# Modulated block: two gated feed-forward layers around a sequence mixer, float32

A Trainium2 kernel in Tile, and a series of changes to it. Each change is traced through the code, then its result is given.

Each feed-forward layer runs as seven block products per factor: `Gate.load` forms a weight operand and splits it into high and low parts in a ring page, `prod` adds three matmuls per block into a PSUM bank, and `step` combines the seven results in `t2` tiles. The order of products is a list, `self.steps`; loads run ahead of it by `depth`, and queued work in `todo` is run from `pump` between matmuls. Input pages for the products come from `Factors`, head weights are preloaded into `fx` pages, and finished tiles are stored to DRAM for the second matrix in `Out`. A generator, `background`, is advanced by `tick` and fills the modulation values. Semaphores are generated by the framework; what the code fixes is the order of first writes within each tag and the number of slots, twelve for `t2` and `fx`, four for each PSUM tag.

## The inputs

The reference program's inputs, by name, type and shape:

~~~text
x: float32 [1, 1024, 1024]
c: float32 [1, 1024]
ctx: float32 [1, 256, 1024]
c_ctx: float32 [1024]
w_ada: float32 [1, 1024, 9216]
b_ada: float32 [1, 9216]
g_ffn1: float32 [1, 1024]
w_ffn1_in: float32 [1, 1024, 5632]
w_ffn1_out: float32 [1, 2816, 1024]
g_mix: float32 [1, 1024]
w_in: float32 [1, 1024, 8208]
b_gates: float32 [1, 16]
conv_qk_w: float32 [1, 3, 2048]
conv_qk_b: float32 [1, 2048]
g_head: float32 [1, 1024]
g_sgu: float32 [1, 1024]
w_s: float32 [1, 4, 128, 128]
b_s: float32 [1, 4, 128]
w_branch_a: float32 [1, 1024, 1024]
w_branch_b: float32 [1, 1024, 1024]
w_out: float32 [1, 1024, 1024]
g_ffn2: float32 [1, 1024]
w_ffn2_in: float32 [1, 1024, 5632]
w_ffn2_out: float32 [1, 2816, 1024]
g_final: float32 [1024]
~~~

## The kernel

This version passes the check below. Parts that the changes do not touch are left out, as marked.

~~~python
from collections import deque
from contextlib import ExitStack
import numpy as np
import concourse.bass as bass
import concourse.tile as tile
from concourse import mybir
F32 = mybir.dt.float32
F32R = mybir.dt.float32r
I32 = mybir.dt.int32
AF = mybir.ActivationFunctionType
ALU = mybir.AluOpType
PSUM = bass.MemoryType.PSUM
DRAM = bass.MemoryType.DRAM
D = 1024
SEQ = 1024
CTX = 256
DFF = 2816
NH = 4
HD = 256
NKT = D // 128
NF = DFF // 128
EPS = 1e-6
BIG = 1e30
NFP = NF // 2
VEC = {}
# ... lines 26 to 32 left out
NVEC = _o
COST = lambda f: getattr(f, 'cost', 512)
MODG = lambda d: d % 2 == 0
PSEQ = (1, 7, 2, 4, 5, 6, 3)
RSEQ = (1, 2, 7, 4, 6, 5, 3)
# ... lines 38 to 42 left out
def _build(ctx, tc, nc, a, out):
    V, S, G, T = nc.vector, nc.scalar, nc.gpsimd, nc.tensor
    def pool(name, **kw):
        return ctx.enter_context(tc.tile_pool(name=name, bufs=1, reuse_waits="tile", **kw))
# ... lines 47 to 51 left out
    hsp = dr.tile([2, NKT, 128, 512], F32, name="hsp")
    ybsp, yasp, osp, gasp, gbsp, mbsp = (dr.tile([2, NKT, 128, 512], F32, name=n)
                                         for n in ("ybsp", "yasp", "osp", "gasp", "gbsp", "mbsp"))
    ksp, qsp, vsp, vnsp = (dr.tile([8, 128, 1024], F32, name=n) for n in ("ksp", "qsp", "vsp", "vnsp"))
    kcsp = dr.tile([8, 128, 256], F32, name="kcsp")
    vcsp = dr.tile([2, 128, 1024], F32, name="vcsp")
    scr = dr.tile([2, 64, 2, 128], F32, name="scr")
    srow = dr.tile([2, NH, 2, 8, 128], F32, name="srow")
    vec = cp.tile([128, NVEC], F32, name="vec")
    nc.sync.dma_start(vec, a["vec"])
    cst = cp.tile([128, 5, 128], F32, name="cst")
# ... lines 63 to 65 left out
    ones = cp.tile([128, 128], F32, name="ones")
    G.memset(ones, 1.0)
    epst = cp.tile([128, 1], F32, name="epst")
# ... lines 69 to 75 left out
    def t2(name, dt=F32, shape=(128, 512)):
        return tp.tile(list(shape), dt, name=name, tag="t2", bufs=12)
    def mm_ps(name):
        return ps.tile([128, 512], F32, name=name, tag="mm", bufs=4)
    def sm_ps(name):
        return ps.tile([128, 512], F32, name=name, tag="sm", bufs=4)
    class Weights:
        def __init__(self, order, name):
            self.c = ExitStack()
            self.pool = self.c.enter_context(tc.tile_pool(name=name, bufs=1, reuse_waits="tile"))
            self.order = deque(order)
            self.ready = deque()
            self.held = 0
            self.n = 0
        def load(self):
            n, i, w = self.order.popleft()
            src = a[n][i]
            if self.n % 4 < 2:
                raw = self.pool.tile([128, w], F32, name="raw", tag="raw", bufs=2)
            else:
                raw = hnp.tile([128, w], F32, name="raw", tag="pg1", bufs=8)
            self.n += 1
            nc.sync.dma_start(raw, src)
            hl = self.pool.tile([128, 2, w], F32R, name="hl", tag="hl", bufs=3)
            split(hl, raw)
            self.ready.append((n, i, hl))
            self.held += 1
        def take(self, n, i):
            if not self.ready:
                self.load()
            n_, i_, hl = self.ready.popleft()
            assert (n, i) == (n_, i_)
            return hl
# ... lines 109 to 112 left out
    def split(hl, src):
        S.copy(hl[:, 0, :], src)
        V.tensor_sub(hl[:, 1, :], src, hl[:, 0, :].bitcast(F32))
    todo = deque()
    def nop():
        pass
    def it(f, *args):
        return lambda: f(*args)
    def slow(fn, *args, cost=1024):
        f = it(fn, *args)
        f.cost = cost
        todo.append(f)
    credit = [0]
    def pump(w):
        credit[0] = min(credit[0] + w, 512) if todo else 0
        while todo and credit[0] >= 512:
            f = todo.popleft()
            credit[0] -= COST(f)
            f()
    def flush():
        while todo:
            todo.popleft()()
    def mm3(pt, terms, first=True):
        n = len(terms) * 3
# ... lines 137 to 142 left out
    def wk(hl, k, w=128, o=0):
        return hl[:, 0, o + k * w:o + (k + 1) * w], hl[:, 1, o + k * w:o + (k + 1) * w]
    def proj(pt, wl, pgs, first):
        mm3(pt, [wk(wl, k) + (pgs[k][:, 0, :], pgs[k][:, 1, :]) for k in range(NKT)], first)
    def hnpage(tb, name):
        return hnp.tile([128, 2, 512], F32R, name=name, tag=f"pg{tb}", bufs=8)
    class Norm:
        act = False
        def __init__(self, h, nt, eng, alt=1):
            self.h, self.nt, self.eng, self.alt = h, nt, eng, alt
        def sq(self, d, first=None):
            nt = self.nt
            if d == 0 if first is None else first:
                self.acc = t2("acc")
                S.activation(self.acc[:, :nt], self.h[d], AF.Square)
            else:
                sq = t2("sq")
                S.activation(sq[:, :nt], self.h[d], AF.Square)
                (self.eng if d % self.alt == 0 else V).tensor_tensor(self.acc[:, :nt], self.acc[:, :nt], sq[:, :nt], ALU.add)
        def sums(self, nj):
# ... lines 163 to 165 left out
            return p4
        def rstd(self):
            nj = self.nt // 128
            p4 = self.sums(nj)
            y = rsqrt(p4[:, :nj], nj, 1.0 / D, self.act)
            self.diag = t2("diag")
            for j in range(nj):
                V.tensor_scalar(self.diag[:, j * 128:(j + 1) * 128], ident, y[:, j:j + 1], None, ALU.mult)
        def bcast(self):
            rb = sm_ps("rb")
            T.matmul(rb[:, :self.nt], ones, self.diag[:, :self.nt], start=True, stop=True)
            self.rb = rb[:, :self.nt]
# ... lines 178 to 182 left out
        def mod(self, d, sc, sh, hi, lo):
# ... lines 184 to 189 left out
            else:
                S.activation(hi, t, AF.Identity, bias=sh[:, d:d + 1])
                V.scalar_tensor_tensor(lo, t, sh[:, d:d + 1], hi.bitcast(F32), ALU.add, ALU.subtract)
        def queue(self, sc, sh, pages, off=0, gap=(6, 4, 0), cost=512):
            todo.extend([nop] * gap[0] + [self.rstd] + [nop] * gap[1] + [self.bcast] + [nop] * gap[2])
            for d in range(NKT):
                def f(d=d):
                    pg = pages[d]
                    self.mod(d, sc, sh, pg[:, 0, off:off + self.nt], pg[:, 1, off:off + self.nt])
                f.cost = cost
                todo.append(f)
        def inplace(self, d, sc, sh):
            t = self.h[d]
            V.scalar_tensor_tensor(t, t, sc[:, d:d + 1], self.rb, ALU.mult, ALU.mult)
            S.activation(t, t, AF.Identity, bias=sh[:, d:d + 1])
    class Tail(Norm):
        act = True
        def __init__(self, h, acc, nt):
            super().__init__(h, nt, V)
            self.p4 = sm_ps("p4")
            for j in range(nt // 128):
                T.matmul(self.p4[:, j:j + 1], acc[:, j * 128:(j + 1) * 128], ones[:, 0:1], start=j == 0, stop=False,
                         skip_group_check=True)
        def sq(self, d, last):
            sq = t2("sq")
            S.activation(sq[:, :self.nt], self.h[d], AF.Square)
            for j in range(self.nt // 128):
                T.matmul(self.p4[:, j:j + 1], sq[:, j * 128:(j + 1) * 128], ones[:, 0:1], start=False, stop=last,
                         skip_group_check=True)
        def sums(self, nj):
            return self.p4
    class Factors:
        def __init__(self, lo, hi):
            self.lo, self.hi = lo, hi
            self.pages = {}
        def put(self, alloc, p, k, src):
            pg = alloc(p)
            split(pg, src)
            self.pages.setdefault(p, {})[k] = pg
        def ready(self, p):
            return len(self.pages.get(p, ())) == 4
        def early(self, alloc, p, k):
            self.put(alloc, p, k, self.lo[k if p == 1 else k + 4])
        def late(self, alloc, half, pairs=False):
            x1, x2, y1, y2 = self.lo[:4], self.lo[4:], self.hi[:4], self.hi[4:]
            def sub(eng, dst, a_, b_):
                return lambda: eng.tensor_tensor(dst, a_, b_, ALU.subtract)
            def put(p, k, src):
                return lambda: self.put(alloc, p, k, src)
            res = []
            for k in range(4):
                res += half(k) + [sub(V, x1[k], y1[k], x1[k]), put(5, k, x1[k])]
            for k in range(4):
                res += half(k + 4) + [sub(V, x1[k], y2[k], x1[k]), put(6, k, x1[k])]
            for k in range(4):
                res += [sub(V, y1[k], y2[k], y1[k]), put(7, k, y1[k])]
            if pairs:
                for k in (1, 2, 3, 0):
                    res += [sub(V, x2[k], x2[k], x1[k]), put(4, k, x2[k]), put(3, k, y2[k])]
                return res
            for k in range(4):
                res += [sub(V, x2[k], x2[k], x1[k]), put(4, k, x2[k])]
            res += [put(3, k, y2[k]) for k in range(4)]
            return res
    SEQ = (1, 6, 5, 7, 2, 4, 3)
    HSEQ = (1, 2, 5, 6, 7, 4, 3)
    class Gate:
        def __init__(self, name, raw, ring, depth, sums, pairs, head):
            self.name, self.raw, self.ring, self.depth, self.sums, self.pairs = name, raw, ring, depth, sums, pairs
            fs = [f for kp in range(pairs) for f in (kp, kp + pairs)]
            self.head = fs[:head]
            self.steps = [(f, p) for p in HSEQ for f in self.head] + [(f, p) for f in fs[head:] for p in SEQ]
            self.order = deque(self.steps)
            self.ready = deque()
            self.held = 0
            self.s = {}
            self.u = {}
            self.g = {}
        def fill(self):
            while self.order and self.held < self.depth:
                self.load()
# ... lines 271 to 282 left out
        def load(self):
            f, p = key = self.order.popleft()
            if p in (1, 2):
                src = self.half(f, 0)[p - 1]
# ... lines 287 to 299 left out
            split(hl, src)
            self.ready.append((key, hl))
            self.held += 1
            if p == 3:
                del self.s[f]
        def prod(self, pt, f, p, pages, first):
            key, hl = self.ready.popleft()
            assert key == (f, p)
            i = 0
            for k in range(4):
                sl = slice(k * 128, (k + 1) * 128)
                for x, y in ((0, 0), (0, 1), (1, 0)):
                    T.matmul(pt, hl[:, x, sl], pages[p][k][:, y, :], start=first and i == 0, stop=i == 11,
                             skip_group_check=not first)
                    i += 1
                pump(512)
            self.held -= 1
            self.fill()
        def step(self, f, p, pages, store):
            u = self.u.setdefault(f, {})
            bank = {1: "A", 2: "A", 6: "B", 7: "B", 4: "B", 5: "C", 3: "C"}[p]
            first = p in (1, 6, 5)
            if first:
                u[bank] = mm_ps("qa") if bank == "A" or bank == "B" and f in self.head else sm_ps("qb")
            pt = u[bank]
            self.prod(pt, f, p, pages, first)
            if p == 1:
                u["p1"] = t2("p1")
                S.copy(u["p1"], pt)
            elif p == 6:
                u["u1"] = t2("u1")
                V.tensor_add(u["u1"], u["p1"], pt)
            elif p == 7:
                u["y2"] = t2("y2")
                V.tensor_add(u["y2"], u["p1"], pt)
                V.tensor_add(u["y2"], u["y2"], u["C"])
            elif p == 2:
                u["x1"] = t2("x1")
                S.activation(u["x1"], pt, AF.Silu)
            elif p == 4:
                V.tensor_add(u["p1"], u["p1"], pt)
                V.tensor_mul(u["x1"], u["x1"], u["p1"])
            elif p == 3:
                x2 = u["u1"]
                V.tensor_add(x2, x2, pt)
                S.activation(x2, x2, AF.Silu)
                V.tensor_mul(x2, x2, u["y2"])
                self.out(f, u["x1"], x2, store)
                del self.u[f]
# ... lines 349 to 356 left out
            def sub(d, x, y):
                return lambda: V.tensor_tensor(d, x, y, ALU.subtract)
            def st(p, t):
                return lambda: store(p, kp, t)
# ... lines 361 to 364 left out
    OSEQ = (1, 2, 4, 7, 6, 5, 3)
    class Out:
        def __init__(self, name, raw, fsp, hlsp, graw, wring, gring, depth):
            self.name, self.raw, self.fsp, self.hlsp = name, raw, fsp, hlsp
            self.graw, self.wring, self.gring, self.depth = graw, wring, gring, depth
            self.order = deque((p, kp) for p in OSEQ for kp in range(NFP))
            self.rw = {}
            self.ready = deque()
        def fill(self):
            while self.order and len(self.ready) < self.depth:
                self.load()
# ... lines 376 to 380 left out
        def load(self):
            p, kp = self.order.popleft()
            if p in self.hlsp:
                g = self.gring()
                nc.sync.dma_start(g.bitcast(F32), self.hlsp[p][kp])
            else:
                g = self.graw()
                nc.sync.dma_start(g, self.fsp[p][kp])
            if p in (1, 2):
                src = self.page(kp if p == 1 else kp + NFP)[0]
            else:
                a11, a21 = self.page(kp)
                a12, a22 = self.page(kp + NFP)
                if p == 7:
                    V.tensor_tensor(a21, a11, a21, ALU.subtract)
# ... lines 396 to 404 left out
            if p not in self.hlsp:
                gr, g = g, self.gring()
                split(g, gr)
            self.ready.append((p, kp, w, g))
        def run(self, post, post3, last, tick, halves=1):
            for p in OSEQ:
                grp = p not in (2, 3)
                adbank[0] = mm_ps if p == 6 else sm_ps
                if grp:
                    pts = [(sm_ps if p in (4, 6) else mm_ps)("po") for _ in range(4)]
                def tile_(pt, kp, m, w, g, cs=slice(0, 512)):
                    sl = slice(m * 128, (m + 1) * 128)
                    for i, (x, y) in enumerate(((0, 0), (0, 1), (1, 0))):
                        T.matmul(pt[:, cs], w[:, x, sl], g[:, y, cs], start=grp and kp == 0 and i == 0,
                                 stop=kp == NFP - 1 and i == 2, skip_group_check=not grp)
                    pump(512 // halves)
                group = self.depth if p == 3 else 0
                for kp in range(NFP - group):
                    p_, kp_, w, g = self.ready.popleft()
                    assert (p, kp) == (p_, kp_)
                    for m, pt in enumerate(pts):
                        tile_(pt, kp, m, w, g)
                    self.fill()
                    if tick is not None and p not in (4, 7) and not (p == 2 and kp > 6):
                        tick()
                for hx in range(halves if p == 3 else 0):
                    cs = slice(hx * 512 // halves, (hx + 1) * 512 // halves)
                    for m, pt in enumerate(pts):
                        for p_, kp_, w, g in list(self.ready)[:group]:
                            assert p_ == p
                            tile_(pt, kp_, m, w, g, cs)
                        post3(m, pt, hx, cs)
                if p != 3:
                    post(p, pts)
            last()
    HLP = (3, 5, 6)
    HEAD = 3
    warm = cp.tile([128, 1], F32, name="warm")
    fx = pool("fx", side="right")
    def fxpage(name, dt=F32R, shape=(128, 2, 512)):
        return fx.tile(list(shape), dt, name=name, tag="fx", bufs=12)
    def fpage(p):
        if p in (1, 2):
            return hnpage(0, "fa")
        return hnpage(1, "fb") if p in (5, 6) else fxpage("fc")
    xps = []
    def xpage(tag, name, shape=(128, 1024), dt=F32):
        if not xps:
            xps.append(pool("x"))
        return xps[0].tile(list(shape), dt, name=name, tag=tag, bufs=4)
    def rawpg(name="rawq"):
        return xpage("raw", name)
    def ringpg(name="ring"):
        return xpage("ring", name, (128, 2, 512), F32R)
    class Stage:
        def __init__(self, nm, w_in, ring2):
            self.nm, self.ring2, self.rg, self.n = nm, ring2, None, 0
            self.c, self.ch = ExitStack(), ExitStack()
            hp = self.ch.enter_context(tc.tile_pool(name="h" + nm, bufs=1, side="right", reuse_waits="tile"))
            self.h = [[hp.tile([128, 512], F32, name="h", tag="h", bufs=16) for _ in range(NKT)] for _ in range(2)]
            self.F = Factors(*self.h)
            self.w_in = w_in
            self.q = None
        def head(self):
            s1s = [fxpage("s1s", F32) for _ in range(2)]
            s1v = deque(pg[:, i, :] for pg in s1s for i in range(2))
            self.q = Gate(self.w_in, lambda f: fxpage("rawh", F32, (128, 1024)), self.ring, 4,
                          lambda n: s1v.popleft(), NFP, HEAD)
            self.heads = [(f, i) for i in (0, 1) for f in self.q.head]
        def preload(self):
            if self.heads:
                f, i = self.heads.pop(0)
                self.q.half(f, i)
                if i:
                    self.q.presum(f)
        def rpage(self, name, shape=(128, 2, 512), dt=F32R):
            return self.rg.tile(list(shape), dt, name=name, tag="ring2", bufs=self.ring2)
        def ring(self):
            i = self.n
            self.n += 1
            if self.rg is None or i % (4 + self.ring2) < 4:
                return xpage("ring", "ring", (128, 2, 512), F32R)
            return self.rpage("ring")
        def store(self, p, kp, t):
            if p in HLP:
                pg = self.rg.tile([128, 2, 512], F32R, name="fhl", tag="sums_h", bufs=2)
                split(pg, t)
                nc.sync.dma_start(self.hlsp[p][kp], pg.bitcast(F32))
            else:
                nc.sync.dma_start(self.fsp[p][kp], t)
        def gate(self, items, tick=None):
            self.fsp = {p: dr.tile([NFP, 128, 512], F32, name=f"fsp{self.nm}{p}") for p in SEQ if p not in HLP}
            self.hlsp = {p: dr.tile([NFP, 128, 2, 512], F32, name=f"fsp{self.nm}{p}") for p in HLP}
            q, F = self.q, self.F
            q.raw = lambda f: xpage("raw", "rawq")
            q.fill()
            for fn in items:
                slow(fn, cost=640)
            for n, (f, p) in enumerate(q.steps):
                while not F.ready(p):
                    todo.popleft()()
                if p == 3 and self.rg is None:
                    self.ch.close()
                    self.rg = self.c.enter_context(tc.tile_pool(name="rg" + self.nm, bufs=1, side="right", reuse_waits="tile"))
                    self.n = 0
                    q.depth = 4 + self.ring2
                    q.sums = lambda n: self.rg.tile([128, 512], F32, name=n, tag="sums", bufs=2)
                    q.mid = lambda: self.rg.tile([128, 512], F32, name="ft", tag="ft", bufs=1)
                q.step(f, p, F.pages, self.store)
                if tick is not None and n % 3 == 0 and n > 42:
                    tick()
            flush()
        def rawpage(self, f):
            if f < 4 or 12 <= f < 16:
                return hnp.tile([128, 1024], F32, name="rw", tag="pg0", bufs=8)
            if f < 12:
                return hnp.tile([128, 1024], F32, name="rw", tag="pg1", bufs=8)
            return fxpage("rw", F32, (128, 1024))
        def outp(self, name, graw, gring, gate, nlo, lo_rows, final, keep, tick=None, halves=1, first=None):
            o = Out(name, self.rawpage, self.fsp, self.hlsp, graw,
                    lambda: xpage("ring", "wring", (128, 2, 512), F32R), gring, 4)
            o.fill()
            h3 = [self.rg.tile([128, 1024], F32, name="h3", tag="sums_h", bufs=2) if d % 4 == 0 else
                  fxpage("h3", F32, (128, 1024)) for d in range(NKT)]
            hv = [[h3[d][:, tb * 512:(tb + 1) * 512] for d in range(NKT)] for tb in range(2)]
            nj = [Norm(hv[tb], 512, V) for tb in range(2)]
            for n_ in nj:
                n_.act = True
            X, Y = [None] * 4, [None] * 4
            def acc(tb, d, src, sq=None):
                V.scalar_tensor_tensor(hv[tb][d], src, gate[:, d:d + 1], hv[tb][d], ALU.mult, ALU.add)
                if sq is not None:
                    nj[tb].sq(d, sq)
                    keep(tb, d, hv[tb][d])
            def later(fs, cost):
                for f in fs:
                    f.cost = cost
                    todo.append(f)
            def post(p, pts):
                ms = list(enumerate(pts))
                if p == 1:
                    for m, pt in ms:
                        X[m] = t2("px")
                        S.copy(X[m], pt)
                elif p == 2:
                    def res(tb, d):
                        return lambda: nc.sync.dma_start(hv[tb][d], hsp[tb, d])
                    later([res(0, d) for d in range(4)], 512)
                    for m, pt in ms:
                        later([res(0, m + 4), res(1, m), res(1, m + 4)], 512)
                        later([lambda m=m, pt=pt: acc(0, m, pt)], 2048)
                elif p == 4:
                    later([lambda m=m, pt=pt: acc(0, m + 4, pt) for m, pt in ms], 2048)
                elif p == 7:
                    for m, pt in ms:
                        Y[m] = t2("py")
                        S.copy(Y[m], pt)
                elif p == 6:
                    S.activation(warm, epst, AF.Sqrt)
                    later([lambda m=m, pt=pt: V.tensor_add(X[m], X[m], pt) for m, pt in ms], 1024)
                    later([lambda m=m: V.tensor_add(Y[m], Y[m], X[m]) for m in range(4)], 1024)
                    for m in range(4):
                        later([lambda m=m: acc(0, m + 4, Y[m]), lambda m=m: nj[0].sq(m + 4, m == 0),
                               lambda m=m: keep(0, m + 4, hv[0][m + 4])], 768)
                    for m in range(4):
                        later([lambda m=m: acc(1, m, X[m]), lambda m=m: nj[0].sq(m, False),
                               lambda m=m: keep(0, m, hv[0][m])], 768)
                elif p == 5:
                    flush()
                    for m, pt in ms:
                        V.tensor_add(Y[m], Y[m], pt)
                    todo.extend([nop, nj[0].rstd])
                    for m in range(4):
                        later([lambda m=m: acc(1, m + 4, Y[m], m == 0)], 2048 // halves)
                    todo.append(lambda: nlo(nj[0]))
                    later([lambda d=d: lo_rows(nj[0], d) for d in range(NKT)], 1536 // halves)
# ... lines 581 to 596 left out
    def rsqrt(src, n, scale, act=False):
        x = cp.tile([128, 8], F32, name="rs_x", tag="rs_x", bufs=2)[:, :n]
        y = cp.tile([128, 8], F32, name="rs_y", tag="rs_y", bufs=2)[:, :n]
        z = cp.tile([128, 8], F32, name="rs_z", tag="rs_z", bufs=2)[:, :n]
# ... lines 601 to 611 left out
    sc2 = cp.tile([128, 2, 8], F32, name="sc2")
    S.activation(sc2[:, 0, :], vs_("c"), AF.Silu)
    S.activation(sc2[:, 1, :], vs_("c_ctx"), AF.Silu)
    mods = cp.tile([128, 9, 2, 8], F32, name="mods")
    cp.tile([128, 32], F32, name="pad")
# ... lines 617 to 643 left out
    def ada_steps(page, accp, m, conds):
        reds = [cp.tile([128, 32], F32, name="adred", tag="adred", bufs=4) for _ in conds]
        for hf in range(2):
            accs = [accp.tile([128, 512], F32, name="adacc", tag=f"adacc{i}", bufs=1) for i in range(len(conds))]
# ... lines 648 to 666 left out
    NQ = 4
    QW = 1024 // NQ
    QD = QW // 128
    KP = 512 // QW
    def ada_pages(qt):
        pages = []
        for kp in range(NKT // KP):
            pg = hnp.tile([128, KP, 2, QW], F32, name="adapg", tag=f"pg{1 - qt // 2}", bufs=8)
            for i in range(KP):
                src = a["w_ada"][kp * KP + i].rearrange("p (m c) -> p m c", m=9)[:, 0:2, qt * QW:(qt + 1) * QW]
                nc.sync.dma_start(pg[:, i], src)
            pages.append(pg)
        return pages
    def ada_mm(pages, mid=None):
        pr = sm_ps("adr")
        for k in range(NKT):
            if k == 4 and mid is not None:
                mid()
            T.matmul(pr[0:2, 0:2 * QW], sc2[:, :, k], pages[k // KP][:, k % KP].rearrange("p m c -> p (m c)"),
                     start=k == 0, stop=k == NKT - 1)
        return pr
    def ada_out(qt, pr):
        row = t2("adrow", shape=(2, 2 * QW))
        S.copy(row, pr[0:2, 0:2 * QW])
        pc = sm_ps("adc")
        for i in range(2 * QD):
            T.matmul(pc[:, 2 * i:2 * i + 2], row[:, i * 128:(i + 1) * 128], ident[0:2, 0:2], start=True, stop=True)
        sl = slice(qt * QD, (qt + 1) * QD)
        bv = vs_("b_ada").rearrange("p (m d) -> p m d", m=9)
        for q in range(2):
            V.tensor_add(mods[:, 0:2, q, sl],
                         pc[:, 0:4 * QD].rearrange("p (m d q) -> p m d q", m=2, q=2)[:, :, :, q], bv[:, 0:2, sl])
            scale_mod(0, 1, q, "g_ffn1", sl)
    smod = cp.tile([128, 3, 2, 8], F32, name="smod")
    def scale_mod(i, m, q, g, sl=slice(0, 8)):
        V.scalar_tensor_tensor(smod[:, i, q, sl], mods[:, m, q, sl], 1.0, vs_(g)[:, sl], ALU.add, ALU.mult)
    hgate = cp.tile([128, 2, 2, 8], F32, name="hgate")
    def half_gate(i, m, q):
        V.tensor_scalar(hgate[:, i, q, :], mods[:, m, q, :], 0.5, None, ALU.mult)
    gcsp = dr.tile([NFP, 2, 128, 2, 256], F32, name="gcsp")
    W = Weights([("w1i", f, 1024) for f in range(2 * NF)], "w1")
    A = Stage("1", "w1i", 3)
    h = A.h
    hcp = [fxpage("hc", F32, (128, 4, 256)) for _ in range(2)]
    hc = [hcp[d // 4][:, d % 4, :] for d in range(NKT)]
    pos = fxpage("pos", F32, (128, 320))
    def load_c(hcp, n):
        for i, pg in enumerate(hcp):
            nc.sync.dma_start(pg, a["cT"][i * n:(i + 1) * n].rearrange("d p t -> p d t"))
    def add_pos(tb, d):
        hv = h[tb][d].rearrange("p (r c) -> p r c", c=64)
        if d < 4:
            pv = pos[:, d * 16 + tb * 8:d * 16 + tb * 8 + 8].unsqueeze(2).to_broadcast([128, 8, 64])
        else:
            o = 64 + (d - 4) * 64
            pv = pos[:, o:o + 64].unsqueeze(1).to_broadcast([128, 8, 64])
        V.tensor_tensor(hv, hv, pv, ALU.add)
    junk = sm_ps("junk")
    for _ in range(10):
        T.matmul(junk[:, 0:128], ones, ones, start=True, stop=True)
    apg = [ada_pages(0)]
    apg.append(ada_pages(1))
    load_c(hcp, 4)
    apg += [ada_pages(2), ada_pages(3)]
    nc.sync.dma_start(cst[:, 1:], a["cst"].rearrange("p (a b) -> p a b", a=5)[:, 1:])
    nc.sync.dma_start(pos, a["pos"])
    hncp = [fxpage("hnc", F32R, (128, 2, 2, 256)) for _ in range(4)]
    hnc = [hncp[d // 2][:, d % 2] for d in range(NKT)]
    nct = Norm(hc, 256, V)
    def mod0(d):
        nct.mod(d, smod[:, 0, 1, :], mods[:, 0, 1, :], hnc[d][:, 0, :], hnc[d][:, 1, :])
    prs = [ada_mm(apg[0])]
    for d in range(NKT):
        nct.sq(d)
    prs.append(ada_mm(apg[1]))
    for qt in range(NQ):
        ada_out(qt, prs[qt])
        if qt < 2:
            prs.append(ada_mm(apg[qt + 2], None if qt else nct.rstd))
        if qt == 0:
            nct.bcast()
        if qt:
            W.load()
        for d in range(qt * QD, (qt + 1) * QD):
            mod0(d)
    n1 = [Norm(h[tb], 512, V) for tb in range(2)]
    s0, b0 = smod[:, 0, 0, :], mods[:, 0, 0, :]
    for f in range(NF):
        if f < NKT:
            for tb in range(2):
                nc.sync.dma_start(h[tb][f], a["xT"][f, :, tb * 512:(tb + 1) * 512])
        if 2 <= f < 2 + NKT:
            for tb in range(2):
                slow(add_pos, tb, f - 2)
                slow(n1[tb].sq, f - 2)
                slow(nc.sync.dma_start, hsp[tb, f - 2], h[tb][f - 2], cost=0)
        if f == 2 + NKT:
            todo.extend([n1[0].rstd, nop, n1[1].rstd, nop, n1[0].bcast, n1[1].bcast])
            for d in range(NKT):
                slow(n1[0].inplace, d, s0, b0)
                slow(A.F.early, fpage, 1 if d < 4 else 2, d % 4)
            for d in range(NKT):
                slow(n1[1].inplace, d, s0, b0)
        if f == 12:
            A.head()
        if f > 12:
            A.preload()
# ... lines 774 to 792 left out
    def adapg1():
        return A.rg.tile([128, 512], F32, name="adapg", tag="adapg", bufs=2)
    class Rg:
        def tile(self, *args, **kw):
            return A.rg.tile(*args, **kw)
# ... lines 798 to 805 left out
    bg = background()
    def tick():
        next(bg, None)
    A.gate(A.F.late(fpage, lambda k: []), tick)
    s1_, b1_ = smod[:, 1, 0, :], mods[:, 3, 0, :]
    FM = Factors(None, None)
    wready, raws = deque(), deque()
    def wload(f):
        if f < 2:
            raw = [t2("rawc") for _ in range(2)]
            for i in range(2):
                nc.sync.dma_start(raw[i], a["w1o"][f][:, i * 512:(i + 1) * 512])
        else:
            pg = rawpg("rawc")
            nc.sync.dma_start(pg, a["w1o"][f])
            raw = [pg[:, i * 512:(i + 1) * 512] for i in range(2)]
        raws.append(raw)
    crn = [0]
    def cring():
        crn[0] += 1
        return A.rpage("wring") if (crn[0] - 1) % 7 < 3 else ringpg("wring")
    def wsplit(f):
        g = A.rg.tile([128, 2, 256], F32R, name="gc", tag=("sums", "adapg")[f % 2], bufs=2)
        nc.sync.dma_start(g.bitcast(F32), gcsp[f // 2, :, :, f % 2].rearrange("y p c -> p y c"))
        raw = raws.popleft()
        hl = []
        for i in range(2):
            hl.append(cring())
            split(hl[-1], raw[i])
        wready.append((hl, g))
    def low(n_, d):
        FM.lo = n_.h
        if d in (3, 4):
            wload(d - 3)
        elif d == 5:
            wsplit(0)
        n_.inplace(d, s1_, b1_)
        FM.early(fpage, 1 if d < 4 else 2, d % 4)
    def fin1(n_):
        FM.hi = n_.h
        todo.extend([nop, n_.rstd, nop, nop, nop, n_.bcast])
        for fn in FM.late(fpage, lambda k: [it(n_.inplace, k, s1_, b1_)], True):
            slow(fn, cost=832)
    A.outp("w1o", lambda: A.rpage("graw", (128, 512), F32), lambda: xpage("raw", "gring", (128, 2, 512), F32R),
           hgate[:, 0, 0, :], lambda n_: n_.bcast(), low, fin1,
           lambda tb, d, t: nc.sync.dma_start(hsp[tb, d], t), tick)
    for _ in bg:
        pass
    hcp = [t2("hc", F32, (128, 2, 256)) for _ in range(4)]
    hc = [hcp[d // 2][:, d % 2, :] for d in range(NKT)]
    load_c(hcp, 2)
    pcs = [mm_ps("pc") for _ in range(4)]
    wload(2)
    wsplit(1)
    for f in range(NF):
        hl, g = wready.popleft()
        for d in range(NKT):
            sl = slice((d % 4) * 128, (d % 4 + 1) * 128)
            pt = pcs[d // 2][:, (d % 2) * 256:(d % 2 + 1) * 256]
            for i, (x, y) in enumerate(((0, 0), (0, 1), (1, 0))):
                T.matmul(pt, hl[d // 4][:, x, sl], g[:, y, :], start=f == 0 and d % 2 == 0 and i == 0,
                         stop=f == NF - 1 and i == 2, skip_group_check=True)
# ... lines 868 to 873 left out
    A.c.close()
    nct = Norm(hc, 256, V)
    nct.act = True
    for d in range(NKT):
        V.scalar_tensor_tensor(hc[d], pcs[d // 2][:, (d % 2) * 256:(d % 2 + 1) * 256], hgate[:, 0, 1, d:d + 1], hc[d],
                               ALU.mult, ALU.add)
        nct.sq(d)
    flexes = []
    def flex(name):
# ... lines 883 to 885 left out
        flexes.append((es, es.enter_context(tc.tile_pool(name=name, bufs=1, side="right", reuse_waits="tile"))))
    def fl(tag, name, shape, dt, bufs):
        return flexes[-1][1].tile(list(shape), dt, name=name, tag=tag, bufs=bufs)
    def raw2(name="raw2"):
        return fl("raw2", name, (128, 1024), F32, 4)
    class Bar:
        up = False
    class Stream:
        def __init__(self):
            self.q, self.ready, self.extra, self.n = deque(), deque(), 0, 0
        def ring(self):
            i = self.n % (4 + self.extra)
            self.n += 1
            return ringpg() if i < 4 else fl("ring2", "ring2", (128, 2, 512), F32R, self.extra)
        def more(self, n):
            self.extra, self.n = n, 0
        def fill(self):
            while self.q and len(self.ready) < 4 + self.extra:
                if isinstance(self.q[0], Bar):
                    if not self.q[0].up:
                        return
                    self.q.popleft()
                    continue
                load, run = self.q.popleft()
                src = load()
                hl = self.ring()
                split(hl, src)
                self.ready.append((run, hl))
# ... lines 914 to 932 left out
    THREE = ((0, 0), (0, 1), (1, 0))
    class Rows:
        def __init__(self, name, emit, early):
            self.name, self.emit = name, emit
            self.r = {}
            self.bar = Bar()
            for i in range(4, 8) if early else ():
                self.get(i, raw2)
# ... lines 941 to 975 left out
        def post(self, p):
            pt, emit = self.pt, self.emit
            if p == 1:
                self.X = [t2("rx") for _ in range(4)]
                for m in range(4):
                    S.copy(self.X[m], pt[m])
            elif p == 2:
                for m in range(4):
                    emit(0, 0, m, None, pt[m])
            elif p == 7:
                self.Y = [t2("ry") for _ in range(4)]
                for m in range(4):
                    S.copy(self.Y[m], pt[m])
            elif p == 6:
                for m in range(4):
                    V.tensor_add(self.X[m], self.X[m], pt[m])
                for m in range(4):
                    emit(0, 1, m, self.X[m], self.B[m])
                for m in range(4):
                    V.tensor_add(self.Y[m], self.Y[m], self.X[m])
            elif p in (5, 3):
                for m in range(4):
                    emit(1, int(p == 5), m, (self.Y if p == 5 else self.X)[m], pt[m])
    class Pair:
        def __init__(self, name, i, emit, ctx_emit=None):
            self.name, self.i, self.emit, self.ctx_emit = name, i, emit, ctx_emit
            self.steps = PSEQ if ctx_emit is None else PSEQ[:1] + (8,) + PSEQ[1:]
# ... lines 1003 to 1065 left out
    def rows_steps(name, emit, side=(), early=False):
# ... lines 1067 to 1078 left out
        return n, r.bar
    def pair_steps(*args):
        pr = Pair(*args)
        for p in pr.steps:
# ... lines 1083 to 1123 left out
    def emit_kq(dram, off):
        pre = {}
        def emit(i, j, half, x, pt):
# ... lines 1127 to 1130 left out
            if half:
                def steps():
                    d_ = raw2("cv")
                    yield from conv3(d_, t, off + i + j, 1024)
# ... lines 1135 to 1164 left out
    GN = gpg[:, 0:160].rearrange("p (i c) -> p i c", i=10)
# ... lines 1166 to 1194 left out
    COL = colpg[:, 0:384].rearrange("p (a b) -> p a b", a=3)
    decB = colpg[:, 384:512]
    def gate_math():
# ... lines 1198 to 1222 left out
        R = t2("R", shape=(128, 2, 128))
        V.tensor_copy(R, rp[:, 0:256].rearrange("p (a b) -> p a b", a=2))
        Q = raw2("Q")[:, 0:640].rearrange("p (a b) -> p a b", a=5)
# ... lines 1226 to 1236 left out
        GR = t2("GR", shape=(1, 256))
# ... lines 1238 to 1242 left out
            def sel_(x):
                return x[:, 0:40].rearrange("p (i h) -> p h i", h=4)[:, h_, :]
# ... lines 1245 to 1285 left out
        CB = t2("CB", shape=(128, 320))
# ... lines 1287 to 1302 left out
        RB = t2("RB", shape=(64, 2, 128))
# ... lines 1304 to 1318 left out
    csp = dr.tile([NH, 2, 128, 514], F32, name="csp")
    def row(d, i, h_):
        return 64 * d + 4 * i + h_
# ... lines 1322 to 1340 left out
    def contexts():
        kv = ctx_load(0)
        yield
        for h_ in range(NH):
            kc, vc_ = kv
            C = [fl("C", "C", (128, 2, 257), F32, 2) for _ in range(2)]
# ... lines 1347 to 1380 left out
        def tile(self, shape, dt, name, tag, bufs):
            return fl(tag, name, shape, dt, bufs)
# ... lines 1383 to 1449 left out
    V.tensor_copy(rsv, rsqrt(ms, 8, 1.0))
    def tiles(name, order, pages, fin):
        raw, banks = {}, {}
        def load(dt, kh):
# ... lines 1454 to 1482 left out
    BOTH = (0, 1)
    AHEAD = [(0, 0, BOTH), (1, 0, BOTH), (0, 1, BOTH), (1, 1, BOTH)] + [(dt, kh, BOTH) for dt in range(2, NKT) for kh in range(2)]
# ... lines 1485 to 1491 left out
        def __init__(self, h_):
            self.h = h_
            self.P, self.iB = {}, {}
# ... lines 1495 to 1529 left out
        def state(self, d, i, ksl, vsl):
            state(self.h, self.C[d], d, i, ksl, vsl, False)
# ... lines 1532 to 1601 left out
    def put_y(hf, ct, sg):
        nc.sync.dma_start(yasp[hf, ct], sg)
# ... lines 1604 to 1627 left out
    FILL = ((4, 6), (0, 2, 4, 6, 7), (0, 2, 4, 6), (0, 1, 2))
    for h_ in range(NH):
# ... lines 1630 to 1649 left out
        if h_ + 1 < NH:
            heads[h_ + 1].inter()
            heads[h_ + 1].scores()
        hd.finish(put_y if h_ + 1 < NH else last_y)
    m = [fxpage("m", F32, (128, 1024)) for _ in range(NKT)]
    def fin_a(dt, tb, pt):
        mv_ = m[dt][:, tb * 512:(tb + 1) * 512]
# ... lines 1657 to 1663 left out
    B = Stage("2", "w2i", 5)
# ... lines 1665 to 1672 left out
    for tb in range(2):
        for d in range(NKT):
            nc.sync.dma_start(h2[tb][d], hsp[tb, d])
    m7, m6 = smod[:, 2, 0, :], mods[:, 6, 0, :]
    B.head()
    n3 = [Norm(h2[tb], 512, V) for tb in range(2)]
    for n_ in n3:
# ... lines 1680 to 1690 left out
    for tb in range(2):
        st.run(2 * NKT)
        if tb == 0:
            todo.extend([nop] * 4 + [n3[0].rstd] + [nop] * 4 + [n3[0].bcast])
            for p in (1, 2):
                for k in range(4):
                    todo.append(lambda k=k, p=p: n3[0].inplace(k if p == 1 else k + 4, m7, m6))
                    todo.append(lambda k=k, p=p: B.F.early(fpage, p, k))
    flush()
    n1_ = n3[1]
    B.gate([n1_.rstd] + [nop] * 5 + [n1_.bcast] + B.F.late(fpage, lambda k: [lambda: n1_.inplace(k, m7, m6)]))
    def put(n_, tb, d, pool_, cs=slice(0, 512)):
        o_ = n_.h[d]
        if pool_:
            G.tensor_tensor(o_, o_, n_.rs, ALU.mult)
        else:
            V.scalar_tensor_tensor(o_, o_, vc("g_final", d), n_.rb, ALU.mult, ALU.mult)
        nc.sync.dma_start(out[d, :, tb * 512 + cs.start:tb * 512 + cs.stop], o_)
    def bc(n_):
        n_.bcast()
        n_.rs = t2("rbs")[:, :n_.nt]
        S.copy(n_.rs, n_.rb)
    def fin2(n_, cs):
        n_.rstd()
        bc(n_)
        for d in (5, 4, 6, 0, 7, 1, 2, 3):
            put(n_, 1, d, d > 4, cs)
# ... lines 1718 to 1720 left out
    B.outp("w2o", lambda: xpage("raw", "graw", (128, 512)), lambda: B.rpage("gring"), hgate[:, 1, 0, :],
           lambda n_: n_.bcast(), lambda n_, d: put(n_, 0, d, False), fin2, lambda tb, d, t: None, halves=2, first=scaled)
def _tiles(w):
    k, n = w.shape
    return np.ascontiguousarray(w.reshape(k // 128, 128, n // 128, 128).transpose(2, 1, 0, 3)).reshape(n // 128, 128, k)
def _cols(v):
    return np.ascontiguousarray(v.reshape(-1, 128).T)
def layout(x, c, ctx, c_ctx, w_ada, b_ada, g_ffn1, w_ffn1_in, w_ffn1_out, g_mix, w_in, b_gates,
# ... lines 1729 to 1731 left out
    def A(v):
        return np.asarray(v)
# ... lines 1734 to 1741 left out
    r["xT"] = np.ascontiguousarray(x.T).reshape(8, 128, 1024)
    r["cT"] = np.ascontiguousarray(ctx.T).reshape(8, 128, 256)
    parts = {
        "b_ada": _cols(A(b_ada)[0]), "g_ffn1": _cols(A(g_ffn1)[0]), "g_mix": _cols(A(g_mix)[0]),
# ... lines 1746 to 1786 left out
def kernel(**inputs):
# ... lines 1788 to 1792 left out
    for name, v in arrs.items():
        arrays[f"in_{name}_dram"] = v
        args[name] = nc.dram_tensor(f"in_{name}_dram", v.shape, mybir.dt.from_np(v.dtype), kind="ExternalInput").ap()
    out = nc.dram_tensor("out_0_dram", (8, 128, 1024), F32, kind="ExternalOutput").ap()
# ... lines 1797 to 1802 left out
~~~

## The check

Each version is built for the chip and then run in the instruction-level simulator with its race detector on. The run must end, and the outputs must be finite and agree with the reference within bounds. A version can fail by a data race (a PSUM bank conflict among them), a semaphore race, a deadlock, NaN or inf, wrong values, a read of memory that it has not written, or a refusal by the build. The simulator fills memory that was never written with NaN and refuses most reads of bytes that still belong to an earlier tile. Tile gives a tile its slot at its first write; tiles of one tag take their slots in the order in which the code first writes them, while other ready work may be reordered; a deadlock over slots is found when the kernel is built.

## Change 1, to the kernel above

~~~diff
--- before.py
+++ after.py
@@ -252,13 +252,16 @@
             res += [put(3, k, y2[k]) for k in range(4)]
             return res
     SEQ = (1, 6, 5, 7, 2, 4, 3)
-    HSEQ = (1, 2, 5, 6, 7, 4, 3)
+    HSEQ = (5, 6, 7, 4, 3)
     class Gate:
         def __init__(self, name, raw, ring, depth, sums, pairs, head):
             self.name, self.raw, self.ring, self.depth, self.sums, self.pairs = name, raw, ring, depth, sums, pairs
             fs = [f for kp in range(pairs) for f in (kp, kp + pairs)]
             self.head = fs[:head]
-            self.steps = [(f, p) for p in HSEQ for f in self.head] + [(f, p) for f in fs[head:] for p in SEQ]
+            two = [self.head[o:o + 2] for o in range(0, head, 2)]
+            self.steps = [(f, p) for fs_ in two for p in (1, 2) for f in fs_] + [(f, p) for p in HSEQ for f in two[0]]
+            self.steps += [(f, p) for fs_ in two[1:] for f in fs_ for p in SEQ if p > 2]
+            self.steps += [(f, p) for f in fs[head:] for p in SEQ]
             self.order = deque(self.steps)
             self.ready = deque()
             self.held = 0
@@ -438,7 +441,7 @@
                     post(p, pts)
             last()
     HLP = (3, 5, 6)
-    HEAD = 3
+    HEAD = 4
     warm = cp.tile([128, 1], F32, name="warm")
     fx = pool("fx", side="right")
     def fxpage(name, dt=F32R, shape=(128, 2, 512)):
@@ -466,11 +469,11 @@
             self.w_in = w_in
             self.q = None
         def head(self):
-            s1s = [fxpage("s1s", F32) for _ in range(2)]
-            s1v = deque(pg[:, i, :] for pg in s1s for i in range(2))
+            s1s = fxpage("s1s", F32)
+            s1v = deque(s1s[:, i, :] for i in range(2))
             self.q = Gate(self.w_in, lambda f: fxpage("rawh", F32, (128, 1024)), self.ring, 4,
-                          lambda n: s1v.popleft(), NFP, HEAD)
-            self.heads = [(f, i) for i in (0, 1) for f in self.q.head]
+                          lambda n: s1v.popleft() if s1v else t2(n), NFP, HEAD)
+            self.heads = [(f, i) for i in (0, 1) for f in self.q.head[:2]]
         def preload(self):
             if self.heads:
                 f, i = self.heads.pop(0)
@@ -677,11 +680,9 @@
                 nc.sync.dma_start(pg[:, i], src)
             pages.append(pg)
         return pages
-    def ada_mm(pages, mid=None):
+    def ada_mm(pages):
         pr = sm_ps("adr")
         for k in range(NKT):
-            if k == 4 and mid is not None:
-                mid()
             T.matmul(pr[0:2, 0:2 * QW], sc2[:, :, k], pages[k // KP][:, k % KP].rearrange("p m c -> p (m c)"),
                      start=k == 0, stop=k == NKT - 1)
         return pr
@@ -739,10 +740,11 @@
     for d in range(NKT):
         nct.sq(d)
     prs.append(ada_mm(apg[1]))
+    nct.rstd()
     for qt in range(NQ):
         ada_out(qt, prs[qt])
         if qt < 2:
-            prs.append(ada_mm(apg[qt + 2], None if qt else nct.rstd))
+            prs.append(ada_mm(apg[qt + 2]))
         if qt == 0:
             nct.bcast()
         if qt:
~~~

This change sets `HEAD` to four, interleaves the first two head factors, finishes the other two singly in `SEQ` order, preloads two factors with `t2` as further sum space, and calls `nct.rstd` earlier. Two things are to be checked: whether `load` forms each operand correctly in the order 1, 2, 6, 5, 7, 4, 3, and whether twelve `t2` slots cover the head tiles and sums live together.

`load` takes products 1 and 2 from `src = self.half(f, 0)[p - 1]`, and `split` only reads `src`, so the raw quarters stay as loaded. For the second pair, `SEQ` without 1 and 2 is 6, 5, 7, 4, 3, the order that every factor of `fs[head:]` follows around its product 2. Forms built in place meet the same sequence, and product 2 reads its quarter before any of them. In `step`, bank B opens at 6 and C at 5, and 7 reads `u["C"]` after 5. Each operand is right.

Count steps from 0. Steps 0 to 7 write four `p1` and four `x1`, steps 10 and 11 two `u1`, steps 12 and 13 two `y2`: twelve. Two sums lie on `s1s`; the third head factor's sum comes with load 18, in the `fill` of step 14, and waits. Step 14 writes no new `t2` tile, and its product 4 ends a `p1`, which frees a slot. `q.sums` moves to `self.rg` at step 16, before load 23 needs the fourth sum. Steps 16 and 17 free both `y2`, and the remaining head steps hold at most eleven.

Verdict: it passes the check.

Result: the version passed the check.

## Change 2, on top of change 1

~~~diff
--- before.py
+++ after.py
@@ -259,8 +259,7 @@
             fs = [f for kp in range(pairs) for f in (kp, kp + pairs)]
             self.head = fs[:head]
             two = [self.head[o:o + 2] for o in range(0, head, 2)]
-            self.steps = [(f, p) for fs_ in two for p in (1, 2) for f in fs_] + [(f, p) for p in HSEQ for f in two[0]]
-            self.steps += [(f, p) for fs_ in two[1:] for f in fs_ for p in SEQ if p > 2]
+            self.steps = [(f, p) for fs_ in two for p in (1, 2) for f in fs_] + [(f, p) for fs_ in two for p in HSEQ for f in fs_]
             self.steps += [(f, p) for f in fs[head:] for p in SEQ]
             self.order = deque(self.steps)
             self.ready = deque()
~~~

This change makes the second pair of head factors run interleaved in `HSEQ` order, as the first pair does, instead of one factor after the other in `SEQ` order. Two things are to be checked: whether twelve `t2` slots cover both factors' `p1`, `x1`, `u1` and `y2` with the sums, and whether the `mm` and `sm` slots cover the pair's A, B and C banks.

Counted from 0, the steps up to 13 write four `p1`, four `x1`, two `u1` and two `y2`: twelve tiles. Loads 18 and 19, product 5 of the second pair, fall in the `fill` of steps 14 and 15, before `q.sums` moves to `self.rg` at step 16, so both sums come from `t2`. Product 4 at those steps writes no new tile and ends one `p1` each; the sums take these slots. Steps 16 and 17 free two `y2`, which the `u1` of steps 20 and 21 replace. With `q.depth` seven or nine, loads 20 and 21, product 6 of the second pair, which read the sums last, stand before step 21. Two `p1`, four `x1` and four `u1` remain, and the `y2` of steps 22 and 23 make twelve.

Bank A and, for head factors, bank B come from `mm_ps`. The four A banks end with the `Silu` of product 2; the four B banks follow. Bank C comes from `sm_ps`, one per factor, four in all. In the second stage `rb` is last read before page 6 is ready at step 10, when only two C banks exist. `tick` starts after step 42, past the head.

Verdict: it passes the check.

Result: the version passed the check.

## Change 3, to the kernel above

~~~diff
--- before.py
+++ after.py
@@ -438,7 +438,7 @@
                     post(p, pts)
             last()
     HLP = (3, 5, 6)
-    HEAD = 3
+    HEAD = 4
     warm = cp.tile([128, 1], F32, name="warm")
     fx = pool("fx", side="right")
     def fxpage(name, dt=F32R, shape=(128, 2, 512)):
@@ -677,11 +677,9 @@
                 nc.sync.dma_start(pg[:, i], src)
             pages.append(pg)
         return pages
-    def ada_mm(pages, mid=None):
+    def ada_mm(pages):
         pr = sm_ps("adr")
         for k in range(NKT):
-            if k == 4 and mid is not None:
-                mid()
             T.matmul(pr[0:2, 0:2 * QW], sc2[:, :, k], pages[k // KP][:, k % KP].rearrange("p m c -> p (m c)"),
                      start=k == 0, stop=k == NKT - 1)
         return pr
@@ -739,10 +737,11 @@
     for d in range(NKT):
         nct.sq(d)
     prs.append(ada_mm(apg[1]))
+    nct.rstd()
     for qt in range(NQ):
         ada_out(qt, prs[qt])
         if qt < 2:
-            prs.append(ada_mm(apg[qt + 2], None if qt else nct.rstd))
+            prs.append(ada_mm(apg[qt + 2]))
         if qt == 0:
             nct.bcast()
         if qt:
~~~

This change sets `HEAD` to four with the step order and preloading rule kept, and calls `nct.rstd` before the `ada_out` loop rather than inside `ada_mm`. Two things are to be checked: whether twelve `fx` slots cover the `hnc`, `s1s` and `rawh` pages live together, and whether twelve `t2` slots cover `p1`, `x1`, `u1` and `y2` of all head factors until a step releases one.

The four `hncp` pages are filled by `mod0` before the `for f in range(NF)` loop. `head` adds two `s1s` pages, and `preload` now makes eight `rawh` pages instead of six, so fourteen pages ask for twelve `fx` slots. The last two in code order wait for older pages, which were written earlier and need nothing from the head. That is a delay and closes no circle.

`self.steps` runs each product of `HSEQ` for all four head factors before the next. Steps 0 to 3 write four `p1`, steps 4 to 7 four `x1`, and steps 12 to 15, product 6, four `u1`. All twelve `t2` slots are taken. Step 16, product 7, writes the first `y2`, the thirteenth tile.

A `p1` is last read at product 4 of its factor; `x1` and `u1` live past that, to product 3. Product 4 accumulates into bank B, the same `pt` that `V.tensor_add(u["y2"], u["p1"], pt)` must read first. So no product 4 can run before its factor's `y2` is written, `y2` waits for a slot, and only product 4 or 3 frees one. The build finds this deadlock.

Verdict: it deadlocks.

Result: the version deadlocked.

~~~text
DeadlockException: Deadlock detected!
Tile rw_5304 (needed by I-5305, InstDMACopy from kernel.py::379) is waiting for a slot of tag 'pg0' of pool 'hn' (bufs=8); all of that tag's slots are held by fa_1221, fa_1255, fa_1302, fa_1336, fa_1372, fa_1406, fa_1453, fa_1487.
Tile rw_5368 (needed by I-5369, InstDMACopy from kernel.py::379) is waiting for a slot of tag 'pg1' of pool 'hn' (bufs=8); all of that tag's slots are held by fb_2016, fb_2038, fb_2060, fb_2082, fb_2103, fb_2124, fb_2145, fb_2166.
Tile rawq_2771 (needed by I-2772, InstDMACopy from kernel.py::275) is waiting for a slot of tag 'raw' of pool 'x' (bufs=4); all of that tag's slots are held by rawq_2521, rawq_2523, rawq_2620, rawq_2622.
[cut]
~~~
